# A change to a kernel

A Trainium2 kernel in Tile for eight cores. Each change is traced through the code before it is run; then its result is given, and at the end why.

## The inputs

From the reference program:

~~~python
D_MODEL = 1024
BATCH = 1
SEQ = 256
DEPTH = 2
N_META = 16
HG_HEADS = 8
HG_DK = 128
HG_DV = D_MODEL // HG_HEADS
HG_DIM_K = HG_HEADS * HG_DK
HG_DIM_V = HG_HEADS * HG_DV
CHUNK = 16
PAD_FRONT = (-N_META) % CHUNK
CONV_DIM = D_MODEL
CONV_WIDTH = 31
D_FF = 2816
N_EXPERTS = 8
TOP_K = 2
D_FF_EXPERT = 3584
N_DENSE = (DEPTH + 1) // 2
N_MOE = DEPTH // 2
DN_ALPHA = (2 * DEPTH) ** 0.25
DN_BETA = (8 * DEPTH) ** -0.25
LN_EPS = 1e-5
RMS_EPS = 1e-6
OFF_Q = 0
OFF_F = OFF_Q + HG_DIM_K
OFF_I = OFF_F + HG_DIM_K
OFF_OG = OFF_I + HG_DIM_V
OFF_CV = OFF_OG + HG_DIM_V
OFF_CG = OFF_CV + CONV_DIM
OFF_GA = OFF_CG + CONV_DIM
OFF_GB = OFF_GA + D_MODEL
IN_COLS = OFF_GB + D_MODEL
kernel_name = "hgrn2_conformer_gated_moe_deepnorm"
~~~

## The kernel

This version passes the check below. Parts that the changes do not touch are left out, as marked.

~~~python
from concourse import mybir
import concourse.bass as bass
import numpy as np
from concourse.dve_ops import TENSOR_MUL_SAT
import ml_dtypes
BF = mybir.dt.bfloat16
F32 = mybir.dt.float32
F16 = mybir.dt.float16
I32 = mybir.dt.int32
ALU = mybir.AluOpType
AF = mybir.ActivationFunctionType
AX = mybir.AxisListType
G8 = [list(range(8))]
T = 272
TP = 288
ALPHA = 4.0 ** 0.25
LN_EPS = 1e-5
RMS_EPS = 1e-6
def input_shard_spec():
    A = ("core_a", "core_b", "hbm")
    return {
        "lower_bounds": (None, A),
# ... lines 23 to 37 left out
def _consts(nc):
# ... lines 39 to 46 left out
    mm = np.tile(m, (4, 1, 1))
# ... lines 48 to 63 left out
    iota = np.tile(np.arange(512, dtype=np.float16)[None], (128, 1))
    ci = nc.inline_tensor(iota, name="ciota")
    return cb, pack.shape[1], ci
def kernel(tc, ins, outs):
    nc = tc.nc
    out = outs[0]
    PE, V, S, P, SY = nc.tensor, nc.vector, nc.scalar, nc.gpsimd, nc.sync
# ... lines 71 to 73 left out
    def dep(ins_from, ins_to):
        tc.add_manual_dep(ins_to.ins, ins_from.ins.name, mybir.DependencyInfo(mybir.DependencyClass.Sync, mybir.DependencyReason.DATA), reason="pace")
    def bcast(outs_ins):
        with tc.collective(replica_groups=G8, shared_outs=[o for o, _, _, _ in outs_ins], sems=len(outs_ins)) as cc:
            for i, (o, x, kind, pat) in enumerate(outs_ins):
                cc.remote_dma_broadcast_einops(o, x, remote_sem=cc.sems[i], **{kind: pat})
            for i, (o, x, kind, pat) in enumerate(outs_ins):
                cc.wait_inc(cc.sems[i], 16, acquire=[o])
    OFF_A, OFF_B, OFF_C = 0, 40960, 40960 + 22528
    EXP = 22528
    W_TOTAL = OFF_C + 3 * EXP
    wpool_cm = tc.sbuf_pool(name="wp", bufs=1)
    wp = wpool_cm.__enter__()
    cp_cm = tc.sbuf_pool(name="cp", bufs=1)
    cp = cp_cm.__enter__()
    def wt(name, shape, off):
        return wp.tile(shape, BF, name=name, offset=off)
# ... lines 91 to 99 left out
    MOE = {}
    def moe_tiles():
        offs = {
            0: (OFF_C, OFF_C + 7168, OFF_C + 14336),
            1: (OFF_C + EXP, OFF_C + EXP + 7168, OFF_C + EXP + 14336),
            2: (OFF_C + 2 * EXP, OFF_C + 2 * EXP + 7168, OFF_C + 2 * EXP + 14336),
            3: (OFF_A, OFF_A + 7168, OFF_A + 14336),
            4: (OFF_A + 22528, OFF_A + 22528 + 7168, OFF_B),
        }
        offs[5] = (OFF_B + 8192, OFF_B + 15360, offs[0][2])
        offs[6] = (offs[0][0], offs[0][1], offs[1][2])
        offs[7] = (offs[1][0], offs[1][1], offs[2][2])
        return offs
    moffs = moe_tiles()
    def load_win(l, g):
        return SY.dma_start(
            out=win[l][g][:],
            in_=ins["w_in"][l].rearrange("(k p) (g c) -> p k g c", p=128, g=8)[:, :, g, bass.ds(pid_sp * 128, 128)],
        )
    def load_sq(l, w, name):
        return SY.dma_start(out=w[l][:], in_=ins[name][l].rearrange("(p k) c -> p k c", k=8))
    lay_cm = tc.sbuf_pool(name="lay", bufs=1)
    sb = lay_cm.__enter__()
    pp_cm = tc.psum_pool(name="pp", bufs=1)
    pp = pp_cm.__enter__()
    def bank(tag, bufs, dt=F32):
        return pp.tile([128, 512] if dt == F32 else [128, 1024], dt, name=tag, tag=tag, bufs=bufs)
    def pj(dt=F32):
        return bank("pj", 3, dt)
    def ps(dt=F32):
        return bank("ms", 2, dt)
# ... lines 131 to 134 left out
    cbt1 = cp.tile([128, nc1], BF, name="cbt1")
    cbt = cp.tile([128, ncb - nc1], BF, name="cbt")
    o = 0
    def take(n):
        nonlocal o
        r = (o, o + n)
        o += n
        return cbt1[:, r[0]:r[1]] if r[1] <= nc1 else cbt[:, r[0] - nc1:r[1] - nc1]
# ... lines 143 to 148 left out
    mhalf = cp.tile([128, 4], F32, name="mhalf")
    V.memset(mhalf[:], -0.5)
    vA = cp.tile([80, 128], BF, name="vA")
    vB = cp.tile([72, 128], BF, name="vB")
    S.dma_start(out=vA[0:8, :], in_=ins["ln_in_g"][:].rearrange("(k p) -> k p", p=128))
    P.dma_start(out=vA[8:16, :], in_=ins["ln_in_b"][:].rearrange("(k p) -> k p", p=128))
    P.dma_start(out=vA[18:80, :], in_=ins["conv_w"][:, :, :].rearrange("l w c -> (l w) c"))
    P.dma_start(out=vA[16:18, :], in_=ins["lower_bounds"][:, :])
    S.activation(mhalf[:, 3:4], mhalf[:, 2:3], AF.Silu)
    for g in (5, 4, 1, 0, 2):
        load_win(0, g)
    SY.dma_start(out=cbt[:], in_=cb[:, nc1:])
    VBL = (("conv_b", 66, 2), ("ln1_g", 0, 16), ("ln1_b", 16, 16), ("ln2_g", 32, 16), ("ln2_b", 48, 16), ("hg_norm_g", 64, 2), ("conv_ln_g", 68, 2), ("conv_ln_b", 70, 2))
    def vb_load(i):
        nm, r0, n = VBL[i]
        src = ins[nm][:, :].rearrange("l (k p) -> (l k) p", p=128) if n == 16 else ins[nm][:, :]
        SY.dma_start(out=vB[r0:r0 + n, :], in_=src)
# ... lines 166 to 171 left out
    iota = cp.tile([128, 512], F16, name="iota")
    wr = cp.tile([128, 8, 8], BF, name="wr")
    lng = cp.tile([128, 3, 128], BF, name="lng")
    bfin = cp.tile([1, 1024], BF, name="bfin")
    gob = cp.tile([2, 2, 128], BF, name="gob")
    hT = sb.tile([128, 8, TP], BF, name="hT")
    V.memset(hT[:, :, 0:15], 0.0)
    V.memset(hT[:, :, 287:288], 0.0)
    Yb = [sb.tile([128, 2, TP], BF, name=f"Y{i}") for i in range(9)]
    F0 = sb.tile([128, TP], F32, name="F0")
# ... lines 182 to 185 left out
    vt = sb.tile([128, 3, 128], BF, name="vt")
    V.memset(vt[:, 0, :], 0.0)
    att8 = sb.tile([128, 256], BF, name="att8")
    att00 = sb.tile([128, 32], BF, name="att00")
    att56 = sb.tile([128, 2, 128], BF, name="att56")
# ... lines 191 to 193 left out
    ub = sb.tile([128, 302], BF, name="ub")
    V.memset(ub[:, 0:30], 0.0)
    x1p = sb.tile([128, TP], BF, name="x1p")
    V.memset(x1p[:, 0:15], 0.0)
    V.memset(x1p[:, 287:288], 0.0)
    yp = sb.tile([128, TP], BF, name="yp")
# ... lines 200 to 202 left out
    def mset(e):
        moe_t[("d", e)] = wt(f"md{e}", [128, 4, 1024], moffs[e][2])
        P.memset(moe_t[("d", e)][0:64, 3, :], 0.0)
    VT = cp.tile([128, 72], F32, name="VT")
    VTh = cp.tile([128, 62], F32, name="VTh")
    LT = cp.tile([128, 80], F32, name="LT")
    def open_ex(l):
        t = [sb.tile([128, 8, 6], F32, name=f"sgc{l}", tag="sgc")]
        t += [sb.tile([128, 8, T], BF, name=f"{n}{l}", tag="ev", bufs=3) for n in ("evc", "evo", "ev2")]
        more = [evl, evm] if l == 1 else [hx, sgx[0]]
        cm = tc.collective(replica_groups=G8, shared_outs=[x[:] for x in t + more], sems=4 + len(more))
        return cm, cm.__enter__(), t
    hx = wt("hx", [128, 8, T], OFF_C + 2 * EXP + 14336)
    sgx = [sb.tile([128, 8, 6], F32, name=f"sgx{i}") for i in range(2)]
    ex0 = open_ex(0)
    TOK = {0: (16, 15), 1: (128, 31), 2: (128, 159)}
    junk = wt("junkx", [16, 1024], OFF_C + EXP)
    sm0 = sb.tile([16, 4], F32, name="sm0")
# ... lines 221 to 223 left out
    def warmx(n):
        p = bank("ad", 1)
        for _ in range(n):
            PE.matmul(p[:], ones, xt[1][:, 0:512], start=True, stop=True)
    def stats(i):
        st = sb.tile([128, 2, 6], F32, name=f"bst{i}")
        V.bn_stats(st[:, 0, :], xt[i][:, 0:512])
        V.bn_stats(st[:, 1, :], xt[i][:, 512:1024])
        mv = sb.tile([128, 4], F32, name=f"mv{i}")
        V.bn_aggr(mv[:, 0:2], st[:, :, :].rearrange("p a b -> p (a b)"))
        V.tensor_scalar(mv[:, 2:3], mv[:, 1:2], LN_EPS, None, ALU.add)
        P.tensor_tensor(mv[:, 3:4], mv[:, 2:3], mhalf[:, 0:1], ALU.pow)
        mvs[i] = mv
    def tposes(i, parts):
        n, c0 = TOK[i]
        for p, ks in parts:
            for j, k in enumerate(ks):
                PE.transpose(p[:, j * 128:j * 128 + n], xnb[i][0:n, k * 128:(k + 1) * 128], ident[0:n, 0:n])
                pts[(i, k)] = p[:, j * 128:j * 128 + n]
    def vnorm(i):
        mv = mvs[i]
        V.tensor_scalar(xnb[i][:], xt[i][:], mv[:, 0:1], mv[:, 3:4], ALU.subtract, ALU.mult)
    def evac(i, ks, eng):
        n, c0 = TOK[i]
        for k in ks:
            if eng is S:
                S.activation(hT[:, k, c0:c0 + n], pts[(i, k)], AF.Identity, scale=LT[:, k:k + 1], bias=LT[:, 8 + k:9 + k])
            else:
                V.tensor_scalar(hT[:, k, c0:c0 + n], pts[(i, k)], LT[:, k:k + 1], LT[:, 8 + k:9 + k], ALU.mult, ALU.add)
# ... lines 253 to 257 left out
    st2 = sb.tile([128, 2, 6], F32, name="bst2")
# ... lines 259 to 262 left out
    mv2 = sb.tile([128, 4], F32, name="mv2")
    V.bn_aggr(mv2[:, 0:2], st2[:, :, :].rearrange("p a b -> p (a b)"))
    mv = sb.tile([128, 6], F32, name="mv0")
    V.tensor_scalar(mv[0:16, 0:1], sm0[:, 0:1], 1 / 1024.0, None, ALU.mult)
    V.tensor_scalar(mv2[:, 2:3], mv2[:, 1:2], LN_EPS, None, ALU.add)
    P.tensor_tensor(mv2[:, 3:4], mv2[:, 2:3], mhalf[:, 0:1], ALU.pow)
    mvs[2] = mv2
    V.tensor_tensor(mv[0:16, 1:2], mv[0:16, 0:1], mv[0:16, 0:1], ALU.mult)
    V.scalar_tensor_tensor(mv[0:16, 2:3], sm0[:, 1:2], 1 / 1024.0, mv[0:16, 1:2], ALU.mult, ALU.subtract)
    V.tensor_scalar(VTh[:], pA[:, 18:80], 0.5, None, ALU.mult)
    V.tensor_scalar(mv[0:16, 2:3], mv[0:16, 2:3], 0.0, LN_EPS, ALU.max, ALU.add)
    P.tensor_tensor(mv[0:16, 3:4], mv[0:16, 2:3], mhalf[0:16, 0:1], ALU.pow)
    V.tensor_copy(VT[:, 0:2], pA[:, 16:18])
    vnorm(2)
    V.tensor_scalar(xnb[0][0:16, :], xt[0][0:16, :], mv[0:16, 0:1], mv[0:16, 3:4], ALU.subtract, ALU.mult)
    pt1a, pt1b = pj(BF), bank("po", 1, BF)
    tposes(1, [(pt1a, range(5)), (pt1b, range(5, 8))])
# ... lines 280 to 282 left out
    tposes(0, [(pt0, range(8))])
    evac(1, range(5), S)
    evac(1, range(5, 8), V)
    h0 = hT[:, :, 15:31]
    V.tensor_tensor(h0, pt0[:].rearrange("p (k t) -> p k t", k=8)[:, :, 0:16], LT[:, 0:8][:, :, None].to_broadcast([128, 8, 16]), ALU.mult)
    V.tensor_tensor(h0, h0, LT[:, 8:16][:, :, None].to_broadcast([128, 8, 16]), ALU.add)
    evac(2, range(4), S)
    warmx(3)
    evac(2, range(4, 8), V)
    diag = [None, None]
    def diag_tile(l):
        diag[l] = sb.tile([128, 31, 128], BF, name=f"diag{l}", tag="diag")
    def build_diag(l, a, z, eng):
        for j in range(a, z):
            c = VTh[:, 31 * l + j:31 * l + j + 1]
            if eng is S:
                S.activation(diag[l][:, j, :], ident, AF.Copy, scale=c)
            else:
                eng.tensor_scalar(diag[l][:, j, :], ident, c, None, ALU.mult)
    diag_tile(0)
    build_diag(0, 19, 31, P)
    lbt = cp.tile([128, 8], F32, name="lbt")
    lbA = cp.tile([128, 2], F32, name="lbA")
    lbB = cp.tile([128, 2], F32, name="lbB")
    lbC = cp.tile([128, 2], F32, name="lbC")
    def bounds():
        V.memset(lbt[:, 0:1], 0.0)
        V.tensor_tensor(lbt[:, 2:3], VT[:, 1:2], VT[:, 0:1], ALU.subtract)
        S.activation(lbt[:, 3:4], lbt[:, 2:3], AF.Tanh, scale=0.5)
        V.tensor_scalar(lbt[:, 1:2], lbt[:, 3:4], 0.5, 0.5, ALU.mult, ALU.add)
        V.tensor_scalar(lbA[:], lbt[:, 0:2], 0.5, -0.5, ALU.mult, ALU.add)
        V.tensor_scalar(lbB[:], lbt[:, 0:2], -0.5, 0.5, ALU.mult, ALU.add)
        V.tensor_scalar(lbC[:], lbt[:, 0:2], 0.5, 0.5, ALU.mult, ALU.add)
    pB = []
    def paramsB():
        pB.append(pj(BF))
        PE.transpose(pB[0][:, 0:72], vB[:], ident[0:72, 0:72])
    def paramsB_copy():
        V.tensor_copy(LT[:, 16:80], pB[0][:, 0:64])
        V.tensor_copy(VT[:, 2:4], pB[0][:, 64:66])
        V.tensor_copy(VT[:, 66:72], pB[0][:, 66:72])
    bounds()
    build_diag(0, 0, 12, V)
    gbx = [cp.tile([128, 8, 2], BF, name=f"gbx{j}") for j in range(2)]
    gown = cp.tile([128, 4], F32, name="gown")
    def gains():
        for j, (gc, bc) in enumerate(((16, 32), (48, 64))):
            V.tensor_scalar(gbx[j][:, :, 0], LT[:, gc:gc + 8], -1.0, None, ALU.mult)
            V.tensor_copy(gbx[j][:, :, 1], LT[:, bc:bc + 8])
        V.tensor_copy(gown[:, 0:1], LT[:, 16:24][:, bass.ds(pid_v, 1)])
        V.tensor_copy(gown[:, 1:2], LT[:, 48:56][:, bass.ds(pid_v, 1)])
        V.tensor_scalar(gown[:, 2:4], gown[:, 0:2], 0.5, None, ALU.mult)
    def warm(n, p=None):
        p = bank("ad", 1) if p is None else p
        for _ in range(n):
            PE.matmul(p[:], ones, cbt[:, 0:512], start=True, stop=True)
    BLK = ((0, 128), (32, 160), (160, 288))
    CB = ((0, 32), (32, 160), (160, 288))
    def tok_sq(x288, name):
        sq = sb.tile([128, TP], BF, name=f"sq{name}", tag="sq", bufs=2)
        S.activation(sq[:], x288, AF.Square)
        return sq
    def tok_mm(x288, sq, name):
        p = ps()
        for b, (a, z) in enumerate(BLK):
            PE.matmul(p[:, b:b + 1], x288[:, a:z], onescol[:, 1:2], start=True, stop=True)
        for b, (a, z) in enumerate(BLK):
            PE.matmul(p[:, 3 + b:4 + b], sq[:, a:z], onescol[:, 1:2], start=True, stop=True)
        return p
    def tok_cp(p, name):
        st = sb.tile([128, 6], F32, name=f"st{name}", tag="st", bufs=2)
        return st, V.tensor_copy(st[:], p[:, 0:6])
    def coef(sg, name, fill1=lambda: None, fill2=lambda: None, fill3=lambda: None):
        s = sb.tile([128, 6], F32, name=f"s{name}", tag="cfs", bufs=2)
        V.tensor_reduce(s[:], sg[:].rearrange("p r f -> p f r"), AX.X, ALU.add)
        v = sb.tile([128, 3], F32, name=f"v{name}", tag="cfv", bufs=2)
        fill1()
        V.tensor_tensor(v[:], s[:, 0:3], s[:, 0:3], ALU.mult)
        fill2()
        V.tensor_tensor(v[:], s[:, 3:6], v[:], ALU.subtract)
        fill3()
        V.tensor_scalar(v[:], v[:], 0.0, LN_EPS, ALU.max, ALU.add)
        rstd = sb.tile([128, 3], F32, name=f"rstd{name}", tag="cfr", bufs=2)
        P.tensor_tensor(rstd[:], v[:], mhalf[:, 0:3], ALU.pow)
        return s, v, rstd
    def diagmm(p, col, name):
        dg = sb.tile([128, TP], BF, name=f"dg{name}", tag="dg", bufs=3)
        for b, (a, z) in enumerate(CB):
            V.tensor_scalar(dg[:, a:z], ident[:, 0:z - a], col[:, b:b + 1], None, ALU.mult)
            PE.matmul(p[:, a:z], ones, dg[:, a:z], start=True, stop=True)
    def ln_aux(sg, name):
        mu, v, rstd = coef(sg, name)
        pR = ps()
        diagmm(pR, rstd, name)
        ms = sb.tile([128, 3, 2], BF, name=f"ms{name}", tag="cfms", bufs=2)
        V.tensor_copy(ms[:, :, 0], mu[:, 0:3])
        V.tensor_tensor(ms[:, :, 1], v[:], rstd[:], ALU.mult)
        pM = ps()
        for b, (a, z) in enumerate(CB):
            PE.matmul(pM[0:2, a:z], ms[:, b, :], ident[:, 0:z - a], start=True, stop=True)
        rs = sb.tile([128, TP], F32, name=f"rs{name}", tag="rs")
        V.tensor_copy(rs[:], pR[:, 0:TP])
        rows = sb.tile([2, TP], BF, name=f"rows{name}", tag="rows")
        S.activation(rows[:], pM[0:2, 0:TP], AF.Copy)
        return rs, rows, rstd
    def rank_rows(parts, gb, dst):
        for w, c, n in parts:
            p = ps()
            for k in range(8):
                PE.matmul(p[0:2, 0:n], gb[:, k, :], w[:, k, 0:n], start=(k == 0), stop=(k == 7))
            S.activation(dst[0:2, c:c + n], p[0:2, 0:n], AF.Copy)
    def own_res(src, lnx, j, name, want):
        p = ps()
        rs, rows, _ = lnx
        PE.matmul(p[:, 0:T], gob[0:2, j, :], rows[0:2, 15:15 + T], start=True, stop=True)
        t = sb.tile([128, T], F32, name=f"own{name}", tag="own")
        V.tensor_tensor(t[:], src, p[:, 0:T], ALU.add)
        V.tensor_tensor(t[:], t[:], rs[:, 15:15 + T], ALU.mult)
        return t
    def layer_mix(l, aux, ex, emit, pe_gap):
        def main(g, stop, ks=range(8), p=None):
            p = pj() if p is None else p
            for k in ks:
                PE.matmul(p[:, 0:T], win[l][g][:, k, :], hT[:, k, 15:15 + T], start=(k == 0), stop=(stop and k == 7))
            return p
        lnx = None
        plain = aux is None
        cm, cc, (sgc, evc, evo, ev2) = ex
        def rank(p, g):
            if not plain:
                PE.matmul(p[:, 0:T], rk1[0:2, g * 128:g * 128 + 128], lnx[1][0:2, 15:15 + T], start=False, stop=True)
        def zev(p, nm):
            if plain:
                return p[:, 0:T]
            z = sb.tile([128, T], BF, name=f"z{nm}{l}", tag="z", bufs=4)
            V.tensor_tensor(z[:], p[:, 0:T], lnx[0][:, 15:15 + T], ALU.mult)
            return z[:]
        def T1(nm, dt=BF, w=T):
            return sb.tile([128, w], dt, name=f"{nm}{l}", tag=nm)
        pg = main(5, plain)
        pv = main(4, plain)
        pf = main(1, plain, range(0, 4))
        if not plain:
            lnx = aux()
            rank(pg, 5)
            rank(pv, 4)
        main(1, plain, range(4, 8), pf)
        rank(pf, 1)
        th, tg = T1("th", F32), T1("tg")
        if plain:
            build_diag(0, 12, 17, S)
        S.activation(tg[:], zev(pg, "g"), AF.Tanh, scale=0.5)
        zv = zev(pv, "v")
        V.scalar_tensor_tensor(ub[:, 30:302], tg[:], 1.0, zv, ALU.add, ALU.mult)
        S.activation(th[:], zev(pf, "f"), AF.Tanh, scale=0.5)
        if plain:
            build_diag(0, 17, 19, S)
        pq = main(0, plain)
        rank(pq, 0)
        zq = zev(pq, "q")
        S.activation(Yb[0][:, 0, 16:16 + T], zq, AF.Silu)
        V.tensor_scalar(Yb[0][:, 1, 15:15 + T], th[:], lbA[:, l:l + 1], lbB[:, l:l + 1], ALU.mult, ALU.add)
        V.tensor_scalar(F0[:, 15:15 + T], th[:], lbB[:, l:l + 1], lbC[:, l:l + 1], ALU.mult, ALU.add)
        tots = [F0]
        def tot_op(lv):
            n = TP >> lv
            tv = tots[lv][:, 0:n].rearrange("p (n h) -> p n h", h=2)
            tt = sb.tile([128, n // 2], F32, name=f"tot{l}_{lv}", tag=f"tot{lv}")
            V.tensor_tensor(tt[:], tv[:, :, 0], tv[:, :, 1], ALU.mult)
            tots.append(tt)
        def chain_lv(lv):
            B = 1 << lv
            Y, Yn = Yb[lv], Yb[lv + 1]
            n = TP // B
            tv = tots[lv][:, 0:n].rearrange("p (n h) -> p n h", h=2)
            Yv = Y[:].rearrange("p s (n h b) -> p s n h b", h=2, b=B)
            Ynv = Yn[:].rearrange("p s (n h b) -> p s n h b", h=2, b=B)
            P.tensor_tensor(Ynv[:, 1, :, 0], Yv[:, 1, :, 0], tv[:, :, 1:2].to_broadcast([128, n // 2, B]), ALU.mult)
            V.tensor_tensor(Ynv[:, 0, :, 1], Yv[:, 0, :, 1], tv[:, :, 0:1].to_broadcast([128, n // 2, B]), ALU.mult)
            S.activation(Ynv[:, 1, :, 1], Yv[:, 1, :, 1], AF.Copy)
            S.activation(Ynv[:, 0, :, 0], Yv[:, 0, :, 0], AF.Copy)
        tot_op(0)
        pvt = pj()
        def vproj(i):
            c, z = CB[i]
            n = z - c
            for k in range(8):
                PE.matmul(pvt[0:n, i * 128:i * 128 + 128], hT[:, k, c:z], win[l][2][:, k, :], start=(k == 0), stop=(plain and k == 7))
            if not plain:
                PE.matmul(pvt[0:n, i * 128:i * 128 + 128], lnx[1][0:2, c:z], rk1[0:2, 256:384], start=False, stop=True)
        def vcopy(i):
            c, z = CB[i]
            n = z - c
            if plain:
                S.activation(vt[0:n, i, :], pvt[0:n, i * 128:i * 128 + 128], AF.Copy)
            else:
                S.activation(vt[0:n, i, :], pvt[0:n, i * 128:i * 128 + 128], AF.Copy, scale=lnx[2][0:n, i:i + 1])
        pc = ps()
        def conv(a, z):
            for j in range(a, z):
                PE.matmul(pc[:, 0:T], diag[l][:, j, :], ub[:, j:j + T], start=(j == 0), stop=(j == 30))
        ad = bank("ad", 1)
        def level(lv):
            Y = Yb[lv]
            for j in range(9):
                if j == 0:
                    d = ad[0:32, 320 + 32 * lv:352 + 32 * lv]
                else:
                    a, jj = (j - 1) // 4, (j - 1) % 4
                    d = ad[32 * jj:32 * jj + 32, lv * 64 + a * 32:lv * 64 + a * 32 + 32]
                PE.matmul(d, Y[:, 1, 32 * j:32 * j + 32], Y[:, 0, 32 * j:32 * j + 32], start=True, stop=True)
        conv(0, 25)
        if l == 0:
            paramsB()
        conv(25, 31)
        for lv in range(5):
            chain_lv(lv)
            if lv < 4:
                tot_op(lv + 1)
        Y5, Y6, Y7, Y8 = Yb[5], Yb[6], Yb[7], Yb[8]
        t5 = tots[5] if len(tots) > 5 else None
        tot_op(4) if t5 is None else None
        t5 = tots[5]
        t6 = sb.tile([128, 4], F32, name=f"t6{l}", tag="t6")
        t7 = sb.tile([128, 2], F32, name=f"t7{l}", tag="t7")
        t5v = t5[:, 1:9].rearrange("p (n h) -> p n h", h=2)
        t6v = t6[:].rearrange("p (n h) -> p n h", h=2)
        def upd(Y, Yn, B, tot, kk=True):
            n = 256 // B
            tv = tot.rearrange("p (n h) -> p n h", h=2)
            Yv = Y[:, :, 32:288].rearrange("p s (n h b) -> p s n h b", h=2, b=B)
            Ynv = Yn[:, :, 32:288].rearrange("p s (n h b) -> p s n h b", h=2, b=B)
            if kk:
                P.tensor_tensor(Ynv[:, 1, :, 0], Yv[:, 1, :, 0], tv[:, :, 1:2].to_broadcast([128, n // 2, B]), ALU.mult)
            V.tensor_tensor(Ynv[:, 0, :, 1], Yv[:, 0, :, 1], tv[:, :, 0:1].to_broadcast([128, n // 2, B]), ALU.mult)
            if kk:
                S.activation(Ynv[:, 1, :, 1], Yv[:, 1, :, 1], AF.Copy)
            S.activation(Ynv[:, 0, :, 0], Yv[:, 0, :, 0], AF.Copy)
# ... lines 521 to 524 left out
        sqc = sb.tile([128, TP], BF, name=f"sqc{l}", tag="sq", bufs=2)
# ... lines 526 to 531 left out
        if True:
            vproj(0)
            vproj(1)
            pst = tok_mm(yp[:], sqc, f"c{l}")
            st, i_st = tok_cp(pst, f"c{l}")
            cc.remote_dma_broadcast_einops(sgc[:], st[:], remote_sem=cc.sems[0], repeat="R p f -> S p R f")
            emit("conv", i_st)
            upd(Y7, Y8, 128, t7[:], kk=False)
            for lv in range(5):
                level(lv)
            vproj(2)
            for i in range(3):
                vcopy(i)
            ab = bank("ab", 1)
            for a in range(2):
                for jj in (0, 2):
                    j = 1 + 4 * a + jj
                    PE.matmul(ab[32 * jj:32 * jj + 32, 32 * a:32 * a + 32], Y5[:, 1, 32 * j:32 * j + 32], Y5[:, 0, 32 * j + 32:32 * j + 64], start=True, stop=True)
            for a in range(2):
                c = 32 + 128 * a
                PE.matmul(ab[0:64, 64 + 64 * a:128 + 64 * a], Y6[:, 1, c:c + 64], Y6[:, 0, c + 64:c + 128], start=True, stop=True)
            PE.matmul(ab[:, 192:320], Y7[:, 1, 32:160], Y7[:, 0, 160:288], start=True, stop=True)
            ac = ps()
            PE.matmul(ac[0:32, 0:256], Y5[:, 1, 0:32], Y8[:, 0, 32:288], start=True, stop=True)
            pog = main(3, plain)
            rank(pog, 3)
            adm = sb.tile([128, 320], BF, name=f"adm{l}", tag="adm")
            V.tensor_tensor(adm[:], ad[:, 0:320], mask[:, 0:320], ALU.mult)
            adc = sb.tile([128, 64], F32, name=f"adc{l}", tag="adc")
            og = T1("og")
            attD = sb.tile([128, 2, 4, 32], BF, name=f"attD{l}", tag="attD")
            adm0 = sb.tile([32, 160], BF, name=f"adm0{l}", tag="adm0")
            def fill1():
                V.tensor_reduce(adc[:], adm[:].rearrange("p (l x) -> p x l", l=5), AX.X, ALU.add)
                P.tensor_tensor(
                    attD[:],
                    adc[:].rearrange("p (a q) -> p a q", a=2)[:, :, None, :].to_broadcast([128, 2, 4, 32]),
                    blk[:, None, :, None].to_broadcast([128, 2, 4, 32]),
                    ALU.mult,
                )
            def fill2():
                V.tensor_tensor(adm0[:], ad[0:32, 320:480], mask[0:32, 320:480], ALU.mult)
            def fill3():
                with nc.allow_low_precision(reason="the level masks are disjoint: one nonzero term"):
                    V.tensor_reduce(att00[0:32, :], adm0[:].rearrange("p (l x) -> p x l", l=5), AX.X, ALU.add)
            att7 = sb.tile([128, 128], BF, name=f"att7{l}", tag="att7")
            S.activation(att56[0:32, :, 32:64], ab[0:32, 0:64].rearrange("p (a q) -> p a q", a=2), AF.Copy)
            S.activation(att56[64:96, :, 96:128], ab[64:96, 0:64].rearrange("p (a q) -> p a q", a=2), AF.Copy)
            S.activation(att56[0:64, :, 64:128], ab[0:64, 64:192].rearrange("p (a q) -> p a q", a=2), AF.Copy)
            S.activation(att7[:], ab[:, 192:320], AF.Copy)
            S.activation(att8[0:32, :], ac[0:32, 0:256], AF.Copy)
            cc.wait_inc(cc.sems[0], 16, acquire=[sgc[:]])
            mu, v, rstd = coef(sgc, f"c{l}", fill1, fill2, fill3)
            pM = ps()
            dgm = sb.tile([128, TP], BF, name=f"dgm{l}", tag="dgm")
            for b, (a, z) in enumerate(CB):
                S.activation(dgm[:, a:z], ident[:, 0:z - a], AF.Copy, scale=mu[:, b:b + 1])
                PE.matmul(pM[:, a:z], ones, dgm[:, a:z], start=True, stop=True)
            po = bank("po", 1)
            mm = [
                (po[:, 32:288], vt[:, 0, :], att8[:]),
                (po[:, 0:32], vt[:, 0, :], att00[:]),
                (po[:, 32:160], vt[:, 1, :], att56[:, 0, :]),
                (po[:, 160:288], vt[:, 2, :], att56[:, 1, :]),
                (po[:, 160:288], vt[:, 1, :], att7[:]),
                (po[:, 32:160], vt[:, 1, :], attD[:, 0].rearrange("p a b -> p (a b)")),
                (po[:, 160:288], vt[:, 2, :], attD[:, 1].rearrange("p a b -> p (a b)")),
            ]
            for i, (d, a, b) in enumerate(mm):
                PE.matmul(d, a, b, start=(i == 0), stop=(i == len(mm) - 1), skip_group_check=True)
            osq = T1("osq", BF, TP)
            S.activation(osq[:], po[:, 0:TP], AF.Square)
            pga = main(6, plain, range(0, 4))
            zo = zev(pog, "o")
            S.activation(og[:], zo, AF.Silu)
            yn = T1("yn", F32)
            V.tensor_tensor(yn[:], yp[:, 15:15 + T], pM[:, 15:15 + T], ALU.subtract)
            pr = ps()
            for b, (a, z) in enumerate(BLK):
                PE.matmul(pr[:, b:b + 1], osq[:, a:z], o128[:, 0:1], start=True, stop=True)
            pR = ps()
            diagmm(pR, rstd, f"cr{l}")
            rv = sb.tile([128, 3], F32, name=f"rv{l}", tag="rv")
            V.tensor_scalar(rv[:], pr[:, 0:3], RMS_EPS, None, ALU.add)
            rr = sb.tile([128, 3], F32, name=f"rr{l}", tag="rr")
            P.tensor_tensor(rr[:], rv[:], mhalf[:, 0:3], ALU.pow)
            main(6, plain, range(4, 8), pga)
            rank(pga, 6)
            V.scalar_tensor_tensor(yn[:], yn[:], VT[:, 68 + l:69 + l], pR[:, 15:15 + T], ALU.mult, ALU.mult)
            oyc, oyo, pog2 = T1("oyc"), T1("oyo"), T1("pg2")
            S.activation(oyc[:], yn[:], AF.Silu, bias=VT[:, 70 + l:71 + l])
            cc.remote_dma_broadcast_einops(evc[:], oyc[:], remote_sem=cc.sems[1], repeat="R (a b) f -> S (R a) b f", sizes=dict(b=8))
            V.scalar_tensor_tensor(pog2[:], og[:], VT[:, 2 + l:3 + l], po[:, 16:288], ALU.mult, ALU.mult)
            pRo = ps()
            diagmm(pRo, rr, f"rr{l}")
            i_o = V.tensor_tensor(oyo[:], pog2[:], pRo[:, 16:288], ALU.mult)
            cc.remote_dma_broadcast_einops(evo[:], oyo[:], remote_sem=cc.sems[2], repeat="R (a b) f -> S (R a) b f", sizes=dict(b=8))
            emit("o", i_o)
            pgb = main(7, plain)
            rank(pgb, 7)
            if plain:
                warm(3)
            tga, tgb = T1("tga"), T1("tgb")
            S.activation(tga[:], zev(pga, "a"), AF.Tanh, scale=0.5)
            S.activation(tgb[:], zev(pgb, "b"), AF.Tanh, scale=0.5)
            hres = T1("hres", F32)
            hown = T1("hown")
            hresg = None
            own = hT[:, bass.ds(pid_v, 1), 15:15 + T].rearrange("p a t -> p (a t)")
            if plain:
                V.tensor_scalar(hres[:], own, ALPHA, None, ALU.mult)
                hresg = T1("hresg", F32)
                gains()
                V.tensor_scalar(gob[0:1, :, :], gob[0:1, :, :], -1.0, None, ALU.mult)
                V.tensor_scalar(hresg[:], hres[:], gown[:, 0:1], None, ALU.mult)
                for e in range(2):
                    mset(e)
            else:
                hfull = own_res(own, lnx, 1, f"m{l}", None)
                V.tensor_copy(hown[:], hfull[:])
                V.tensor_scalar(hres[:], hfull[:], ALPHA, None, ALU.mult)
            cc.wait_inc(cc.sems[1], 16, acquire=[evc[:]])
            cc.wait_inc(cc.sems[2], 16, acquire=[evo[:]])
            pyc, py = pj(), pj()
            for r in range(8):
                PE.matmul(pyc[:, 0:T], wcv[l][:, r, :], evc[:, r, :], start=(r == 0), stop=(r == 7))
            mx = sb.tile([128, T], BF, name=f"mx{l}", tag="pg2")
            mx2 = sb.tile([128, T], BF, name=f"mxb{l}", tag="og")
            mix = T1("mix")
            V.scalar_tensor_tensor(mx2[:], tgb[:], 1.0, pyc[:, 0:T], ALU.add, ALU.mult)
            for r in range(8):
                PE.matmul(py[:, 0:T], whg[l][:, r, :], evo[:, r, :], start=(r == 0), stop=(r == 7))
            V.scalar_tensor_tensor(mx[:], tga[:], 1.0, py[:, 0:T], ALU.add, ALU.mult)
            i_m = V.tensor_tensor(mix[:], mx[:], mx2[:], ALU.add)
            cc.remote_dma_broadcast_einops(ev2[:], mix[:], remote_sem=cc.sems[3], repeat="R (a b) f -> S (R a) b f", sizes=dict(b=8))
            emit("mix", i_m)
            pe_gap()
            cc.wait_inc(cc.sems[3], 16, acquire=[ev2[:]])
        px = pj()
        for r in range(8):
            PE.matmul(px[:, 0:T], wou[l][:, r, :], ev2[:, r, :], start=(r == 0), stop=(r == 7))
        xg = None
        if plain:
            xg = T1("xg")
            V.scalar_tensor_tensor(xg[:], px[:, 0:T], gown[:, 2:3], hresg[:], ALU.mult, ALU.add)
        V.scalar_tensor_tensor(x1p[:, 15:15 + T], px[:, 0:T], 0.5, hres[:], ALU.mult, ALU.add)
        return hown, ev2, x1p[:, 15:15 + T], xg
    def gather_x(xg, st, name):
        sg = sb.tile([128, 8, 6], F32, name=f"sg{name}", tag="sg")
        bcast([(hT[:, :, 15:15 + T], xg[:], "repeat", "R p f -> S p R f"), (sg[:], st[:], "repeat", "R p f -> S p R f")])
        return sg
    def chain(anchor, fns):
        first = True
        for f in fns:
            i = f()
            if first and anchor is not None:
                dep(anchor, i)
            first = False
    def sl_ffn(w, name, a, z):
        return lambda: SY.dma_start(out=w[:, a:z, :], in_=ins[name][0].rearrange("(k p) f -> p k f", p=128)[:, a:z, :])
    def moe_parts(e):
        og_ = moffs[e][0]
        def gu(key, off, src, a, z):
            def f():
                if ("w", e) not in moe_t:
                    moe_t[("w", e)] = wt(f"mw{e}", [128, 8, 896], og_)
                t = moe_t[("w", e)]
                return SY.dma_start(out=t[:, a:z, 0:448] if key == "g" else t[:, a:z, 448:896], in_=ins[src][0, e].rearrange("(k p) f -> p k f", p=128)[:, a:z, :])
            return f
        def dn(q):
            def f():
                if ("d", e) not in moe_t:
                    mset(e)
                t, src = moe_t[("d", e)], ins["moe_w_down"][0, e]
                if q < 3:
                    return SY.dma_start(out=t[:, q, :], in_=src[64 + 128 * q:192 + 128 * q])
                MOE[e] = (moe_t[("w", e)], t)
                return SY.dma_start(out=t[64:128, 3, :], in_=src[0:64])
            return f
        res = [gu(c, og_, n_, 2 * q, 2 * q + 2) for c, n_ in (("g", "moe_w_gate"), ("u", "moe_w_up")) for q in range(4)]
        return res + [dn(q) for q in range(4)]
    MQ = [p for e in range(8) for p in moe_parts(e)]
    def mq(n):
        r = MQ[:n]
        del MQ[:n]
        return r
    CH = {}
    FF = [sl_ffn(fg, "ffn_w_gate", 0, 4), sl_ffn(fg, "ffn_w_gate", 4, 8), sl_ffn(fu, "ffn_w_up", 0, 4), sl_ffn(fu, "ffn_w_up", 4, 8)]
    def fd1():
        return SY.dma_start(out=fd[:, 0:2, :], in_=ins["ffn_w_down"][0, 0:256].rearrange("(b p) d -> p b d", p=128))
    def fd2():
        return SY.dma_start(out=fd[0:96, 2, :], in_=ins["ffn_w_down"][0, 256:352])
    W1 = [(lambda g=g: load_win(1, g)) for g in (5, 4, 1, 0, 2, 3, 6, 7)]
    W1 += [lambda: load_sq(1, wcv, "w_conv_out"), lambda: load_sq(1, whg, "w_hg_out"), lambda: load_sq(1, wou, "w_out")]
    def gobl(j):
        a, b = (("ln1_g", "ln1_b"), ("ln2_g", "ln2_b"))[j]
        SY.dma_start(out=gob[0:1, j, :], in_=ins[a][0:1, bass.ds(pid_sp * 128, 128)])
        SY.dma_start(out=gob[1:2, j, :], in_=ins[b][0:1, bass.ds(pid_sp * 128, 128)])
# ... lines 730 to 735 left out
    def emit0(k, i):
        if k == "conv":
            chain(i, FF + mq(1))
        elif k == "o":
            chain(i, W1[0:1] + mq(2))
        elif k == "mix":
            chain(i, W1[1:2] + [fd2])
    SM = [
# ... lines 744 to 750 left out
    rkf = sb.tile([2, 704], BF, name="rkf", tag="rk")
    def gap0():
        rank_rows([(fg, 0, 352), (fu, 352, 352)], gbx[0], rkf)
    def exchange_x(ex, xg, name, emit, gap):
        cm, cc, j, dst, sg = ex
        cc.remote_dma_broadcast_einops(dst, xg[:], remote_sem=cc.sems[j], repeat="R p f -> S p R f")
        gap()
        sq = tok_sq(x1p[:], name)
        p = tok_mm(x1p[:], sq, name)
        st, i = tok_cp(p, name)
        cc.remote_dma_broadcast_einops(sg[:], st[:], remote_sem=cc.sems[j + 1], repeat="R p f -> S p R f")
        emit(i)
        cc.wait_inc(cc.sems[j], 16, acquire=[dst])
# ... lines 764 to 772 left out
    FB = ((0, 128), (128, 128), (256, 96))
    act = sb.tile([128, 3, T], BF, name="fact")
    fp = {}
    def fmain(w, wi, b, p=None, ks=range(8)):
        c, n = FB[b]
        p = pj() if p is None else p
        for k in ks:
            PE.matmul(p[0:n, 0:T], w[:, k, c:c + n], hx[:, k, :], start=(k == 0), stop=False)
        fp[(wi, b)] = p
    def frank(wi, b):
        c, n = FB[b]
        PE.matmul(fp[(wi, b)][0:n, 0:T], rkf[0:2, wi * 352 + c:wi * 352 + c + n], lnf[1][0:2, 15:15 + T], start=False, stop=True)
    def fev(b):
        c, n = FB[b]
        zg = sb.tile([128, T], BF, name=f"zg{b}", tag="z", bufs=4)
        V.tensor_tensor(zg[0:n, :], fp[(0, b)][0:n, 0:T], lnf[0][0:n, 15:15 + T], ALU.mult)
        sgl = sb.tile([128, T], BF, name=f"sgl{b}", tag="sgl", bufs=2)
        S.activation(sgl[0:n, :], zg[0:n, :], AF.Silu)
        V.tensor_tensor(act[0:n, b, :], sgl[0:n, :], fp[(1, b)][0:n, 0:T], ALU.mult)
# ... lines 792 to 810 left out
    part = sb.tile([128, 8, T], BF, name="part", tag="ev", bufs=3)
    rp = sb.tile([128, 8, T], BF, name="rp", tag="ev", bufs=3)
    bcm = tc.collective(replica_groups=G8, shared_outs=[rp[:], hT[:, :, 15:15 + T], sgx[1][:]], sems=3)
    exb = (bcm, bcm.__enter__())
    FN = (128, 128, 96)
    def fdown(pd, m, bs):
        for b in bs:
            PE.matmul(pd[:, 0:T], fd[0:FN[b], b, m * 128:m * 128 + 128], act[0:FN[b], b, :], start=(b == 0), stop=(b == 2))
    def fdev(pd, m):
        if m % 2:
            return S.activation(part[:, m, :], pd[:, 0:T], AF.Copy)
        return V.tensor_copy(part[:, m, :], pd[:, 0:T])
# ... lines 823 to 834 left out
    cc = exb[1]
    cc.remote_dma_broadcast_einops(rp[:], part[:], remote_sem=cc.sems[0], rearrange="R p S f -> S p R f")
    cc.wait_inc(cc.sems[0], 16, acquire=[rp[:]])
    hfull = own_res(xg[:], lnf, 0, "f", None)
    h1res = sb.tile([128, T], F32, name="h1res", tag="hres")
    V.tensor_scalar(h1res[:], hfull[:], ALPHA, None, ALU.mult)
    h1resg = sb.tile([128, T], F32, name="h1resg", tag="hresg")
    V.tensor_scalar(h1resg[:], h1res[:], gown[:, 1:2], None, ALU.mult)
    rsg = sb.tile([128, T], F32, name="rsg")
    V.tensor_scalar(rsg[:], lnf[0][:, 15:15 + T], gown[:, 1:2], None, ALU.mult)
    build_diag(1, 9, 18, V)
    rk1 = sb.tile([2, 1024], BF, name="rk1", tag="rk")
# ... lines 847 to 850 left out
    t2 = sb.tile([128, T], F32, name="t2", tag="own")
    V.tensor_tensor(t2[:], px[:, 0:T], rsg[:], ALU.mult)
    xg2 = sb.tile([128, T], BF, name="xg2", tag="xg")
    V.tensor_tensor(xg2[:], t2[:], h1resg[:], ALU.add)
    t3 = sb.tile([128, T], F32, name="t3", tag="own2")
# ... lines 856 to 860 left out
    evl = cp.tile([128, 8, 20], F32, name="evl")
    evm = wt("evm", [128, 8, 2, 128], OFF_A + 36864)
    def emit1(k, i):
        if k == "conv":
            chain(i, mq(8))
        elif k == "o":
            rank_rows([(win[1][7], 7 * 128, 128)], gbx[1], rk1)
            chain(i, mq(4))
        elif k == "mix":
            chain(i, mq(5))
    def gap1():
        warm(2)
        router_prep()
        mset(4)
        warm(5)
    router = {}
    def router_prep():
        wrg = cp.tile([128, 8, 10], BF, name="wrg")
        wrb = cp.tile([128, 8, 8], BF, name="wrb")
        P.memset(wrg[:], 1.0)
        V.tensor_tensor(wrg[:, :, 0:8], wr[:], LT[:, 24:32][:, :, None].to_broadcast([128, 8, 8]), ALU.mult)
        V.tensor_tensor(wrb[:], wr[:], LT[:, 40:48][:, :, None].to_broadcast([128, 8, 8]), ALU.mult)
        pGB = ps()
        for k in range(8):
            PE.matmul(pGB[:, 0:8], ones, wrg[:, k, 0:8], start=(k == 0), stop=(k == 7))
        for k in range(8):
            PE.matmul(pGB[:, 8:16], ones, wrb[:, k, :], start=(k == 0), stop=(k == 7))
        GB = cp.tile([128, 16], F32, name="GB")
        V.tensor_copy(GB[:], pGB[:, 0:16])
        V.scalar_tensor_tensor(GB[:, 8:16], iota[:, 0:8], -1e-6, GB[:, 8:16], ALU.mult, ALU.add)
        wrown = cp.tile([128, 10], BF, name="wrown")
        V.tensor_copy(wrown[:], wrg[:, bass.ds(pid_v, 1), :].rearrange("p a e -> p (a e)"))
        router["GB"], router["wrown"] = GB, wrown
    ex1 = open_ex(1)
    def aux1():
        r = ln_aux(sg2, "b0")
        mset(3)
        return r
    hown, ev2, x1, _ = layer_mix(1, aux1, ex1, emit1, gap1)
    GB, wrown = router["GB"], router["wrown"]
    x1sq = sb.tile([128, T], BF, name="x1sq", tag="pg2")
    S.activation(x1sq[:], x1[:], AF.Square)
    ptm, plg = ps(), ps()
    def tokmajor(i):
        c = 16 + 128 * i
        for r in range(8):
            PE.matmul(ptm[:, i * 128:i * 128 + 128], ev2[:, r, c:c + 128], wou[1][:, r, :], start=(r == 0), stop=False)
        for n_, q in enumerate((ahi, ahi, alo, alo)):
            PE.matmul(ptm[:, i * 128:i * 128 + 128], hown[:, c:c + 128], q, start=False, stop=(n_ == 3))
    tokmajor(0)
    for i in range(2):
        c = 16 + 128 * i
        PE.matmul(plg[:, 10 * i:10 * i + 9], x1[:, c:c + 128], wrown[:, 0:9], start=True, stop=True)
        PE.matmul(plg[:, 10 * i + 9:10 * i + 10], x1sq[:, c:c + 128], wrown[:, 9:10], start=True, stop=True)
    tokmajor(1)
    lgp = cp.tile([128, 20], F32, name="lgp")
    i_l = V.tensor_copy(lgp[:], plg[:, 0:20])
    cc = ex1[1]
    cc.remote_dma_broadcast_einops(evl[:], lgp[:], remote_sem=cc.sems[4], repeat="R p f -> S p R f")
    chain(i_l, mq(1))
    x1m = cp.tile([128, 2, 128], BF, name="x1m")
    i_xm = S.activation(x1m[:].rearrange("p a b -> p (a b)"), ptm[:, 0:256], AF.Copy, scale=0.5)
    cc.remote_dma_broadcast_einops(evm[:], x1m[:], remote_sem=cc.sems[5], repeat="R p a f -> S p R a f")
    pp_cm.__exit__(None, None, None)
    lay_cm.__exit__(None, None, None)
    mp_cm = tc.sbuf_pool(name="moe", bufs=1)
    mp = mp_cm.__enter__()
    pq_cm = tc.psum_pool(name="pq", bufs=1)
    pq = pq_cm.__enter__()
    def qs(dt=F32):
        return pq.tile([128, 512] if dt == F32 else [128, 1024], dt, name="qs", tag="qs", bufs=2)
    pgu = [pq.tile([128, 512], F32, name=f"pgu{i}") for i in range(4)]
    pdn = [pq.tile([128, 512], F32, name=f"pdn{i}") for i in range(2)]
    def M(nm, shape, dt=F32, **kw):
        return mp.tile(shape, dt, name=nm, **kw)
    acts = [M(f"acts{i}", [128, 4, 256], BF) for i in range(2)]
    xn = M("xnm", [128, 2, 1024], BF, tag="tC")
    for b in range(4):
        warm(2 if b else 3, pgu[b])
    for i in range(2):
        warm(1, pdn[i])
    mu, sq, rstd, nm = M("mu", [128, 2]), M("msq", [128, 2]), M("rstd", [128, 2]), M("nm", [128, 2])
    t1, lg, top = M("t1", [128, 2, 8]), M("lg", [128, 2, 8]), M("top", [128, 2, 8])
    SS = M("SS", [128, 2, 2, 8], BF)
    cc.wait_inc(cc.sems[4], 16, acquire=[evl[:]])
    lsum = M("lsum", [128, 20])
    i_ls = V.tensor_reduce(lsum[:], evl[:].rearrange("p r f -> p f r"), AX.X, ALU.add)
    chain(i_ls, mq(68 - (96 - len(MQ))))
    CH.update({1: mq(4) + mq(8), 2: mq(4) + mq(8), 3: mq(4)})
    lv = lsum[:].rearrange("p (i f) -> p i f", i=2)
    V.tensor_scalar(mu[:], lv[:, :, 8], 1 / 1024.0, None, ALU.mult)
    V.tensor_tensor(sq[:], mu[:], mu[:], ALU.mult)
    V.scalar_tensor_tensor(sq[:], lv[:, :, 9], 1 / 1024.0, sq[:], ALU.mult, ALU.subtract)
    V.tensor_scalar(sq[:], sq[:], 0.0, LN_EPS, ALU.max, ALU.add)
    P.tensor_tensor(rstd[:], sq[:], mhalf[:, 0:2], ALU.pow)
    V.tensor_tensor(t1[:], GB[:, None, 0:8].to_broadcast([128, 2, 8]), mu[:, :, None].to_broadcast([128, 2, 8]), ALU.mult)
    V.tensor_tensor(t1[:], lv[:, :, 0:8], t1[:], ALU.subtract)
    V.scalar_tensor_tensor(nm[:], mu[:], -1.0, rstd[:], ALU.mult, ALU.mult)
    V.tensor_tensor(lg[:], t1[:], rstd[:, :, None].to_broadcast([128, 2, 8]), ALU.mult)
    V.tensor_tensor(lg[:], lg[:], GB[:, None, 8:16].to_broadcast([128, 2, 8]), ALU.add)
    for i in range(2):
        V.max(top[:, i], lg[:, i])
    V.tensor_tensor(SS[:, 1], lg[:], top[:, :, 1:2].to_broadcast([128, 2, 8]), ALU.is_ge)
    cc.wait_inc(cc.sems[5], 16, acquire=[evm[:]])
    ex1[0].__exit__(None, None, None)
    S.activation(xn[:, 0].rearrange("p (r c) -> p r c", r=8), evm[:, :, 0, :], AF.Identity, scale=rstd[:, 0:1], bias=nm[:, 0:1])
    V.tensor_scalar(xn[:, 1].rearrange("p (r c) -> p r c", r=8), evm[:, :, 1, :], mu[:, 1:2], rstd[:, 1:2], ALU.subtract, ALU.mult)
    pr = qs()
    PE.matmul(pr[:, 0:8], triu, SS[:, 1, 0], start=True, stop=True)
    PE.matmul(pr[:, 8:16], ones, SS[:, 1, 0], start=True, stop=False)
    PE.matmul(pr[:, 8:16], triu, SS[:, 1, 1], start=False, stop=True)
    PE.matmul(pr[:, 16:24], ones, SS[:, 1, 0], start=True, stop=False)
    PE.matmul(pr[:, 16:24], ones, SS[:, 1, 1], start=False, stop=True)
    warm(4, pgu[0])
    reg = M("reg", [1, 16], I32)
    V.tensor_scalar(reg[:, 0:8], pr[0:1, 16:24], 1.0, None, ALU.max)
    Ses = [M(f"Se{i}", [128, 2, 256], BF) for i in range(2)]
    def onehot(e):
        for i in range(2):
            V.tensor_scalar(Ses[e % 2][:, i, :], iota[:, 1:257], rsel[:, i, e:e + 1], None, ALU.is_equal)
    rsel = M("rsel", [128, 2, 8])
    V.scalar_tensor_tensor(rsel[:], pr[:, 0:16].rearrange("p (i e) -> p i e", i=2), 1.0, SS[:, 1], ALU.add, ALU.mult)
    cn = M("cn", [128, 24])
    V.tensor_copy(cn[:], pr[:, 0:24])
    onehot(0)
    xet = [M(f"xe{i}", [128, 8, 256], BF) for i in range(2)]
    yT = M("yT", [128, 8, 768], BF)
    ry = [M(f"ry{i}", [128, 8, 256], BF) for i in range(2)]
    gbc = M("gbc", [128, 1024], BF)
    fev, fst = M("fev", [128, 8, 4]), M("fst", [128, 4])
    evf = M("evf", [128, 2, 8, 128], BF)
    fcm = tc.collective(replica_groups=G8, shared_outs=[ry[0][:], ry[1][:], fev[:], evf[:]], sems=4)
    fin = (fcm, fcm.__enter__())
    sgb = [M(f"sgb{i}", [128, 4, 256], BF) for i in range(2)]
    rps, rvs, rss, sVs, sAs = {}, {}, {}, {}, {}
    def dispatch(e, r):
        pk = qs() if e or r == 0 else pgu[r]
        for h in range(2):
            k = 2 * r + h
            for i in range(2):
                PE.matmul(
                    pk[:, h * 256:h * 256 + 256].shape_from_register(rps[e]),
                    xn[:, i, k * 128:k * 128 + 128],
                    Ses[e % 2][:, i, :].shape_from_register(rps[e]),
                    start=(i == 0), stop=(i == 1), skip_group_check=True,
                )
        for h in range(2):
            k = 2 * r + h
            if r % 2:
                S.activation(xet[e % 2][:, k, :].shape_from_register(rss[e]), pk[:, h * 256:h * 256 + 256].shape_from_register(rss[e]), AF.Identity, scale=LT[:, 24 + k:25 + k], bias=LT[:, 40 + k:41 + k])
            else:
                V.tensor_scalar(xet[e % 2][:, k, :].shape_from_register(rvs[e]), pk[:, h * 256:h * 256 + 256].shape_from_register(rvs[e]), LT[:, 24 + k:25 + k], LT[:, 40 + k:41 + k], ALU.mult, ALU.add)
    def load_counts(eng, d, a, z):
        vals = nc.values_load_multi_w_load_instructions(
            reg[0:1, a:z], engines=[eng.engine], min_val=1, max_val=256,
            skip_runtime_bounds_check_because="each is a sum of 0/1 over 256 rows, clamped to at least 1",
        )[1]
        for e in range(a, z):
            d[e] = eng.shape_register(e)
            eng.move_shape([d[e]], [[(1, vals[e - a])]])
    def load_starts(eng, d):
        vals = nc.values_load_multi_w_load_instructions(
            reg[0:1, 8:15], engines=[eng.engine], min_val=0, max_val=512,
            skip_runtime_bounds_check_because="exclusive prefix sums of counts that total 512 (two experts per row, 256 rows)",
        )[1]
        for e in range(7):
            d[e] = vals[e]
        s7.append(nc.values_load_multi_w_load_instructions(
            reg[0:1, 15:16], engines=[eng.engine], min_val=256, max_val=512,
            skip_runtime_bounds_check_because="512 minus the last expert's count, which is at most 256",
        )[1][0])
    s7 = []
    load_counts(PE, rps, 0, 1)
    load_counts(S, rss, 0, 1)
    load_counts(V, rvs, 0, 1)
    for r in range(4):
        dispatch(0, r)
    onehot(1)
# ... lines 1039 to 1042 left out
    load_counts(V, rvs, 1, 8)
    V.tensor_tensor(SS[:, 0], lg[:], top[:, :, 0:1].to_broadcast([128, 2, 8]), ALU.is_equal)
    df, w12 = M("df", [128, 2]), M("w12", [128, 2, 2])
    zz, cum, strt = M("zz", [128, 8]), M("cum", [128, 8]), M("strt", [128, 8])
    V.memset(zz[:], 1.0)
    V.tensor_tensor_scan(cum[:], zz[:], cn[:, 16:24], 0.0, ALU.mult, ALU.add)
    V.tensor_tensor(df[:], top[:, :, 0], top[:, :, 1], ALU.subtract)
    V.tensor_tensor(strt[:], cum[:], cn[:, 16:24], ALU.subtract)
    V.tensor_copy(reg[:, 8:16], strt[0:1, :])
    S.activation(df[:], df[:], AF.Tanh, scale=0.5)
# ... lines 1053 to 1058 left out
    def gates():
        P.tensor_tensor(pos[:], cn[:, 0:16].rearrange("p (i e) -> p i e", i=2), strt[:, None, :].to_broadcast([128, 2, 8]), ALU.add)
        P.tensor_tensor(pm[:], SS[:], pos[:, None].to_broadcast([128, 2, 2, 8]), ALU.mult)
        V.tensor_reduce(rk[:], pm[:], AX.X, ALU.add)
        P.tensor_tensor(rk[:, 1], rk[:, 1], rk[:, 0], ALU.subtract)
        P.tensor_scalar(w12[:, :, 0], df[:], 0.5, 0.5, ALU.mult, ALU.add)
        P.tensor_scalar(w12[:, :, 1], df[:], -0.5, 0.5, ALU.mult, ALU.add)
        for i in range(2):
            for j in range(2):
                P.tensor_scalar(S3[:, j, i], iota[:], rk[:, j, i:i + 1], w12[:, i, j:j + 1], ALU.is_equal, ALU.mult)
            P.tensor_tensor(S3[:, 0, i], S3[:, 0, i], S3[:, 1, i], ALU.add)
            P.tensor_scalar(res[:, i], x1m[:, i], mu[:, i:i + 1], rstd[:, i:i + 1], ALU.subtract, ALU.mult)
            P.tensor_tensor(res[:, i], res[:, i], lng[:, 0, :], ALU.mult)
            P.tensor_tensor(res[:, i], res[:, i], lng[:, 1, :], ALU.add)
    COLS = ((0, 1), (3, 4), (2, 5), (6,))
# ... lines 1074 to 1084 left out
        def silu(dst, dlo, lo, n_):
            S.activation(
                sg[dlo:dlo + 64, dst, :].shape_from_register(rss[e]),
                pgu[b][lo:lo + 64, n_ * 256:n_ * 256 + 256].shape_from_register(rss[e]), AF.Silu)
        def mul(dst, lo, n_):
            V.custom_op(
                TENSOR_MUL_SAT,
                out=acts[e % 2][lo:128, dst, :].shape_from_register(rvs[e]),
                in0=sg[lo:128, dst, :].shape_from_register(rvs[e]),
                in1=pgu[b][lo:128, n_ * 256:n_ * 256 + 256].shape_from_register(rvs[e]),
                s0=3.0e38, s1=-3.0e38,
            )
# ... lines 1097 to 1132 left out
    def gate_transpose():
        for i in range(2):
            pt = qs(BF)
            for c in range(4):
                PE.transpose(pt[:, c * 128:c * 128 + 128], S3[:, 0, i, c * 128:c * 128 + 128], ident)
            S.activation(SgT[:, :, i * 128:i * 128 + 128], pt[:, 0:512].rearrange("p (c t) -> p c t", c=4), AF.Copy)
# ... lines 1139 to 1154 left out
    cc = fin[1]
# ... lines 1156 to 1164 left out
        cc.wait_inc(cc.sems[h], 16, acquire=[ry[h][:]])
# ... lines 1166 to 1187 left out
    yo = M("yo", [128, 2, 128], BF)
    V.tensor_tensor(yo[:], x2m[:], lng[:, None, 2, :].to_broadcast([128, 2, 128]), ALU.mult)
    cc = fin[1]
    cc.remote_dma_broadcast_einops(fev[:], fst[:], remote_sem=cc.sems[2], repeat="R p f -> S p R f")
    cc.remote_dma_broadcast_einops(evf[:], yo[:], remote_sem=cc.sems[3], repeat="R p a f -> S p a R f")
    cc.wait_inc(cc.sems[2], 16, acquire=[fev[:]])
    fs, fm, fv, fr = M("fs", [128, 4]), M("fm", [128, 2]), M("fv", [128, 2]), M("fr", [128, 2])
    V.tensor_reduce(fs[:], fev[:].rearrange("p r f -> p f r"), AX.X, ALU.add)
    V.scalar_tensor_tensor(fv[:], fs[:, 0:2], 2.0 ** -20, fs[:, 0:2], ALU.mult, ALU.mult)
    V.scalar_tensor_tensor(fv[:], fs[:, 2:4], 1 / 1024.0, fv[:], ALU.mult, ALU.subtract)
    V.tensor_scalar(fv[:], fv[:], 0.0, LN_EPS, ALU.max, ALU.add)
    V.reciprocal(fv[:], fv[:])
    V.tensor_scalar(fm[:], fs[:, 0:2], -1 / 1024.0, None, ALU.mult)
# ... lines 1201 to 1206 left out
    cc.wait_inc(cc.sems[3], 16, acquire=[evf[:]])
# ... lines 1208 to 1227 left out
~~~

## The check

Each version is built for the chip and then run in the instruction-level simulator with its race detector on. The run must end, and the outputs must be finite and agree with the reference within bounds. A version can fail by a data race, a semaphore race, a deadlock, NaN or inf, wrong values, a read of memory that it has not written, or a refusal by the build. The simulator fills memory that was never written with NaN and refuses most reads of bytes that still belong to an earlier tile. Tile gives a tile its slot at its first write; tiles of one tag take their slots in the order in which the code first writes them, while other ready work may be reordered; a deadlock over slots is found when the kernel is built. The race detector takes semaphore waits and drains, with what follows from them, as order. Queue order serves between TensorE's matmuls and transposes, except in the row-tile case below; on another engine it does not order a compute instruction's write after an earlier compute instruction's read, whatever the distance. It also counts as data races, when nothing orders them, two engines on one PSUM bank and 32-partition quadrant, reads included; two matmuls from different row tiles of one tiling mode into one bank and quadrant; and two Pool instructions in which different Q7 cores both read or both write the same 16 partitions, the cores being counted from each operand's start partition. A wait on an engine's compute instruction covers its earlier compute instructions. Most reads of SBUF or PSUM bytes last written under another tensor's name are refused, padding included.

## Change 1, to the kernel above

~~~diff
--- before.py
+++ after.py
@@ -359,11 +359,10 @@
         fill1()
         V.tensor_tensor(v[:], s[:, 0:3], s[:, 0:3], ALU.mult)
         fill2()
-        V.tensor_tensor(v[:], s[:, 3:6], v[:], ALU.subtract)
+        V.scalar_tensor_tensor(v[:], s[:, 3:6], LN_EPS, v[:], ALU.add, ALU.subtract)
+        rstd = sb.tile([128, 3], F32, name=f"rstd{name}", tag="cfr", bufs=2)
+        P.tensor_scalar(rstd[:], v[:], LN_EPS, -0.5, ALU.max, ALU.pow)
         fill3()
-        V.tensor_scalar(v[:], v[:], 0.0, LN_EPS, ALU.max, ALU.add)
-        rstd = sb.tile([128, 3], F32, name=f"rstd{name}", tag="cfr", bufs=2)
-        P.tensor_tensor(rstd[:], v[:], mhalf[:, 0:3], ALU.pow)
         return s, v, rstd
     def diagmm(p, col, name):
         dg = sb.tile([128, TP], BF, name=f"dg{name}", tag="dg", bufs=3)
@@ -611,10 +610,8 @@
                 PE.matmul(pr[:, b:b + 1], osq[:, a:z], o128[:, 0:1], start=True, stop=True)
             pR = ps()
             diagmm(pR, rstd, f"cr{l}")
-            rv = sb.tile([128, 3], F32, name=f"rv{l}", tag="rv")
-            V.tensor_scalar(rv[:], pr[:, 0:3], RMS_EPS, None, ALU.add)
             rr = sb.tile([128, 3], F32, name=f"rr{l}", tag="rr")
-            P.tensor_tensor(rr[:], rv[:], mhalf[:, 0:3], ALU.pow)
+            P.tensor_scalar(rr[:], pr[:, 0:3], RMS_EPS, -0.5, ALU.add, ALU.pow)
             main(6, plain, range(4, 8), pga)
             rank(pga, 6)
             V.scalar_tensor_tensor(yn[:], yn[:], VT[:, 68 + l:69 + l], pR[:, 15:15 + T], ALU.mult, ALU.mult)
~~~

### Trace

1. The diff, in order.
 - Hunk 1, first line, in `coef`: the subtract into `v` (SBUF, [128, 3], F32, tag "cfv") becomes a VectorE `scalar_tensor_tensor` that adds `LN_EPS` first.
 - Hunk 1, second part: the clamp on V goes. `rstd` (tag "cfr", bufs 2) is declared before `fill3()` and written by `P.tensor_scalar(rstd[:], v[:], LN_EPS, -0.5, ALU.max, ALU.pow)`, without `mhalf`.
 - Hunk 2, in `layer_mix`: tile `rv{l}` (tag "rv") and its V instruction go. `rr` is written by `P.tensor_scalar(rr[:], pr[:, 0:3], RMS_EPS, -0.5, ALU.add, ALU.pow)`.
 - No semaphore or wait is edited by hand.

2. Values of hunk 1. Before, with a = s[3:6] and m = s[0:3]^2, `v` was max(a - m, 0) + eps and `rstd` its power -0.5. Now `v` = (a + eps) - m, and `rstd` = max(v, eps)^-0.5. For a - m = 0.4 both give 0.40001^-0.5. For a - m = 0, as on the padding rows where `x1p` is zero, both give (1e-5)^-0.5, about 316. For a - m = -1e-7 the old base is 1e-5 and the new one is max(9.9e-6, 1e-5) = 1e-5, so the two agree up to rounding.

3. Who reads `v` after `coef`? `ln_aux` does: `V.tensor_tensor(ms[:, :, 1], v[:], rstd[:], ALU.mult)`. With the clamp gone from `v`, can this go bad? For 0.40001 the product is the standard deviation, as before. For a slightly negative a - m it is 9.9e-6 times 316 instead of 1e-5 times 316, which is negligible. It stays finite, since `rstd` has the base clamped. `layer_mix` takes `mu, v, rstd` and its printed lines do not read `v` again. The value question closes here.

4. Order and slots in hunk 1. V writes `v`, then P reads it: a cross-engine dependency on a tile, for which the waits are generated from the accesses. In place, `v` is both in1 and out at the same positions, as in the removed subtract. `fill3` writes `att00` from `adm0` and touches neither `v` nor `rstd`. Tag "cfr" has no other user printed between the old and new declaration points, so the order of first writes does not change: c0, then later names. The slot question closes on that order.

5. Operands of the first P instruction: `v` and `rstd` are both tiles of `sb`, an SBUF pool, start at partition 0 and have shape [128, 3]. The kernel already uses two-op `P.tensor_scalar` in `gates` and `ALU.pow` on P with `tensor_tensor`. Whether max with pow is accepted in one Pool instruction is not contradicted by anything printed; the Trainium skill does not say.

6. Removed block of hunk 2: `rv` was read only by the removed P instruction in the printed code. (`rvs` is a separate dictionary.) The V instruction did one more thing than add a constant: it moved `pr[:, 0:3]` from its source into SBUF tile `rv`. Where does `pr` live?

7. Following `pr`: `pr = ps()`; `ps` returns `bank("ms", 2, dt)`; `bank` returns `pp.tile([128, 512], F32, ...)`; and `pp` comes from `tc.psum_pool(name="pp", bufs=1)`. So `pr` is one 2 KiB PSUM bank, filled by `PE.matmul(pr[:, b:b + 1], osq[:, a:z], o128[:, 0:1], ...)` for b = 0, 1, 2. Columns 0 to 2 are written on all 128 partitions, since each `BLK` is 128 wide, so the bytes are not unwritten.

8. Which engine reads them now? `PE, V, S, P, SY = nc.tensor, nc.vector, nc.scalar, nc.gpsimd, nc.sync`, so `P` is GpSimd. The Trainium skill's page "PSUM — Partial Sum Buffer" states that GpSimd has no read or write port to PSUM and that a GpSimd operation with a PSUM operand fails the back end's verifier. Before, V read the bank and P saw only `rv` and `mhalf`. Now P is named explicitly, so no engine choice can move the instruction to VectorE. It is emitted for l = 0 and again for l = 1, inside `if True:`, unconditionally.

9. Remaining place in hunk 2: `rr` is still an SBUF tile, later read by `diagmm(pRo, rr, ...)`, with shape [128, 3] unchanged. The arithmetic, (pr + 1e-6)^-0.5, matches the old pair. The lines left out do not decide anything here.

10. Weighing: hunk 1 is equivalent in value and ordered by tile dependencies. Hunk 2 hands a PSUM operand to GpSimd, independent of schedule and data, and the fault precedes any simulated run. The forecast is that the build refuses the kernel at the `rr` instruction of layer 0.

Verdict before the run: the build refuses it (chance of passing: 3 in 100).

### Result

The version was refused by the build.

~~~text
AssertionError: tensor_scalar on nc.gpsimd: op0=max and op1=pow must each be one of bypass, add, subtract, mult, max, min, is_equal, is_gt, is_ge, is_le, is_lt, the Pool engine's TENSOR_SCALAR op set (neuron-cc: NCC_IXCG966 "Instruction engine check failed (Pool)"; a bit-vector op pair is a Vector-engine-only form there, NCC_IBIR766). not_equal and the bit-vector ops run on nc.vector.tensor_scalar; divide, pow, mod and abs_max on neither engine's tensor_scalar
~~~

## Trying a fix

The message names `op0=max` and `op1=pow`, so it stops at the `rstd` instruction that the change added in `coef`. Its list of operations for Pool's tensor_scalar has no pow, and it says that VectorE's form has none either. Step 5 left that acceptance open. The `rr` line in `layer_mix` makes the same slip with add and pow, and it also reads the PSUM bank `pr`, as step 8 found. The power has to be taken by `P.tensor_tensor` with `mhalf`, as `stats` does. For `rstd` the clamp can stay on Pool as a one-operation tensor_scalar, which keeps the shortened VectorE part of `coef`. For `rr` a VectorE instruction must first bring `pr` into SBUF, so the removed `rv` pair returns.

~~~diff
--- before.py
+++ after.py
@@ -362,5 +362,6 @@
         V.scalar_tensor_tensor(v[:], s[:, 3:6], LN_EPS, v[:], ALU.add, ALU.subtract)
         rstd = sb.tile([128, 3], F32, name=f"rstd{name}", tag="cfr", bufs=2)
-        P.tensor_scalar(rstd[:], v[:], LN_EPS, -0.5, ALU.max, ALU.pow)
+        P.tensor_scalar(rstd[:], v[:], LN_EPS, None, ALU.max)
+        P.tensor_tensor(rstd[:], rstd[:], mhalf[:, 0:3], ALU.pow)
         fill3()
         return s, v, rstd
@@ -612,5 +613,7 @@
             diagmm(pR, rstd, f"cr{l}")
             rr = sb.tile([128, 3], F32, name=f"rr{l}", tag="rr")
-            P.tensor_scalar(rr[:], pr[:, 0:3], RMS_EPS, -0.5, ALU.add, ALU.pow)
+            rv = sb.tile([128, 3], F32, name=f"rv{l}", tag="rv")
+            V.tensor_scalar(rv[:], pr[:, 0:3], RMS_EPS, None, ALU.add)
+            P.tensor_tensor(rr[:], rv[:], mhalf[:, 0:3], ALU.pow)
             main(6, plain, range(4, 8), pga)
             rank(pga, 6)
~~~

Max alone is in the message's list, and `build_diag` already runs a one-operation tensor_scalar on Pool. Both powers take the tensor_tensor form used in `stats`, and Pool no longer reads PSUM. The new in-place step on `rstd` keeps the same 128 partitions and gets its wait from Tile. The `rv` tile takes back only the space it had in the passing kernel. The unclamped `v` shifts values negligibly; the changed order before `fill3` is a small risk. Chance of passing: 92 in 100.

The patched version passed the check.

The pass confirms that Pool takes max alone in `tensor_scalar`, for `rstd`, and pow in `tensor_tensor`, for `rstd` and `rr`. The try put two points too strictly. ScalarE can read PSUM too, so it could have brought `pr` into SBUF. A Sqrt on ScalarE with a VectorE reciprocal is another way to the power. The patch cures the fault. It keeps hunk 1's folded `LN_EPS` and a clamp on Pool, at the price of a second Pool instruction for `rstd`, and it gives up hunk 2 whole. Each hunk of the patch was run only with the other, so neither is proven alone, and the patched version was not run on a chip.

## Why change 1 failed

The deciding rule comes from the message: both ops of a `tensor_scalar` on Pool have to be in that instruction's own op set. Max is in it and pow is not, although Pool takes pow in `tensor_tensor`. Before the change the exponent was the tile `mhalf` in `P.tensor_tensor`, so this rule was not touched. By the skill page, the PSUM operand on `rr` would be refused as well; that refusal was not run. Before the change V brought `pr` into `rv`, so Pool read no PSUM.

On a chip. The build refuses this version, so no program exists and nothing reaches a chip.

The trace in hindsight. The outcome was reached by a wrong cause. Step 10 decided it with "the build refuses the kernel at the `rr` instruction of layer 0"; the refusal came at the earlier `rstd` instruction in `coef`. Step 5 asked the right question but went on without an answer, and the trace never put that question to `rr`. The PSUM operand found in steps 7 and 8 is a second fault by the skill page, not run; the patched version does not have it, since V again reads `pr` into `rv`.

To carry over. When a change moves an operation into another instruction, as here a `tensor_tensor` power into a `tensor_scalar` on `nc.gpsimd`, check each op against that instruction's own op set: pow being accepted in `tensor_tensor` does not carry over. Check also that dropping a V copy does not leave GpSimd reading PSUM.
